# A change to a kernel

A Trainium2 kernel in raw Bass. Each change is traced through the code before it is run; then its result is given, and at the end why.

## The inputs

From the reference program:

~~~python
D_MODEL = 1024
BATCH = 1
SEQ = 1024
DEPTH = 2
GRID_W = 64
Q_BLOCK = 128
HEAD_DIM = 64
EPS = 1e-6
ROPE_THETA = 10000.0
A_HEADS = 8
A_KV_HEADS = 2
A_GROUPS = A_HEADS // A_KV_HEADS
A_Q = A_HEADS * HEAD_DIM
A_KV = A_KV_HEADS * HEAD_DIM
A_OUT = A_Q
B_HEADS = 8
B_NOPE = 64
B_ROPE = 32
B_V = 64
B_Q_LORA = 256
B_KV_LORA = 128
B_OUT = B_HEADS * B_V
C_HEADS = 16
C_KV_HEADS = 4
C_GROUPS = C_HEADS // C_KV_HEADS
C_Q = C_HEADS * HEAD_DIM
C_KV = C_KV_HEADS * HEAD_DIM
WINDOW = 128
EVEN_IN = A_Q + 2 * A_KV + A_OUT + B_Q_LORA + B_KV_LORA + B_ROPE + B_OUT
EVEN_MIX = A_OUT + B_OUT
ODD_IN = C_Q + 2 * C_KV + C_Q
ODD_MIX = C_Q
N_EVEN = (DEPTH + 1) // 2
N_ODD = DEPTH // 2
DEPTH_2 = 1
CHUNK = 64
D_MIX = D_MODEL
D_LRU = D_MIX // 2
LRU_BLOCKS = 8
LRU_BLOCK = D_LRU // LRU_BLOCKS
CONV_WIDTH = 4
LRU_C = 8.0
GLA_HEADS = 4
GLA_DV = (D_MIX - D_LRU) // GLA_HEADS
GLA_DK = GLA_DV // 2
GLA_K = GLA_HEADS * GLA_DK
GLA_V = GLA_HEADS * GLA_DV
GATE_RANK = 16
GATE_TAU = 16.0
def setup_inputs(seed=0):
    out = dict(first_inputs(seed))
    for name, value in second_inputs(seed + 1).items():
        if name != "x":
            out[name + "_2"] = value
    return out
def setup_inputs(seed=0):
    import zlib
    import numpy as np
    out = dict(_drawn_inputs(seed))
    spreads = {}
    factors = {'norm_w': 8.0,
     'a_q_norm': 8.0,
     'a_k_norm': 8.0,
     'b_q_lora_norm': 8.0,
     'b_kv_lora_norm': 8.0,
     'c_sink': 8.0,
     'norm1_2': 2.899,
     'lru_ba_2': 36.326,
     'lru_bi_2': 32.542,
     'gla_b_alpha_2': 8.0,
     'gla_norm_2': 6.818,
     'norm2_2': 4.29,
     'final_norm_2': 7.767,
     'conv_b_2': 3.217}
    for name, (base, spread) in spreads.items():
        noise = np.random.default_rng([zlib.crc32(name.encode()), seed]).standard_normal(out[name].shape)
        drawn = base * np.exp(spread * noise) if base else spread * noise
        out[name] = __import__('jax').numpy.asarray(drawn.astype(out[name].dtype))
    for name, factor in factors.items():
        out[name] = (out[name] * factor).astype(out[name].dtype)
    return out
~~~

## The kernel

This version passes the check below. Parts that the changes do not touch are left out, as marked.

~~~python
from contextlib import ExitStack
import numpy as np
import concourse.bass as bass
from concourse import mybir
F32 = mybir.dt.float32
F32R = mybir.dt.float32r
ALU = mybir.AluOpType
ACT = mybir.ActivationFunctionType
AX_X = mybir.AxisListType.X
P = 128
SEQ = 1024
DM = 1024
TT = SEQ // P
DT = DM // P
# ... lines 15 to 17 left out
GRID_W = 64
# ... lines 19 to 30 left out
E_Q, E_K, E_V, E_GA, E_CQ, E_CKV, E_KR, E_GB = 0, 512, 640, 768, 1280, 1536, 1664, 1696
O_Q, O_K, O_V, O_G = 0, 1024, 1280, 1536
S_LX, S_LG, S_Q, S_K, S_V, S_G, S_Z = 0, 512, 1024, 1280, 1536, 2048, 2560
def shape_constants():
# ... lines 35 to 43 left out
    row, col = tok // GRID_W, tok % GRID_W
# ... lines 45 to 47 left out
    at = angles(tok, B_ROPE)
# ... lines 49 to 56 left out
    at, where = 0, {}
# ... lines 58 to 61 left out
class Signal:
    def __init__(self, sem, known):
        self.sem, self.known, self.n, self.values = sem, known, 0, {}
    def up(self, *key, by=1):
        self.n += by
        self.values[key] = self.n
        return self.sem, by
    def landed(self, *key):
        return self.up(*key, by=16)
    def at(self, *key):
        return self.sem, (1 if self.known is None else self.known[key])
    def all_so_far(self):
        return self.sem, self.n
    def steps(self, *names):
        return [Step(self, name) for name in names]
# ... lines 77 to 79 left out
    def up(self, *key):
        return self.chain.up(self.name, *key)
    def at(self, *key):
        return self.chain.at(self.name, *key)
def rows(i, n=P):
    return slice(i * n, (i + 1) * n)
def halves(h):
    return slice(h * HALF, (h + 1) * HALF)
def build(nc, d, where, known):
    pe, act, dve, pool, sp = nc.tensor, nc.scalar, nc.vector, nc.gpsimd, nc.sync
    ctx = ExitStack()
    signals = {}
    def signal(name):
        signals[name] = Signal(ctx.enter_context(nc.semaphore(name)), known[name] if known else None)
        return signals[name]
    BASE = 16512
    def place(name, kb, shape, dt=F32):
        return nc.alloc_sbuf_tensor_at(name, shape, dt, offset=BASE + int(kb * 1024))
# ... lines 98 to 100 left out
    ps = ctx.enter_context(nc.psum_tensor("ps", [P, 8, HALF], F32))
    def pair(b, r=slice(0, P)):
        return ps[r, b:b + 2, :].rearrange("p b n -> p (b n)")
    MOD = place("MOD", 0, [P, 48])
    COLA = place("COLA", 0.25, [P, P])
    COLB = place("COLB", 0.75, [P, 48])
    GS = place("GS", 1.0, [P, 2, DT])
    ONEC = place("ONEC", 1.0625, [P, 1])
    CS = place("CS", 1.09375, [P, DT])
    MS, SR, RC, RC2 = (place(n, 1.125 + 0.03125 * i, [P, TT]) for i, n in enumerate(("MS", "SR", "RC", "RC2")))
    GAINS = place("GAINS", 1.25, [P, DT])
    QKG = place("QKG", 1.28125, [P, 5])
    S1 = place("S1", 1.3125, [P, TT])
    SML = place("SML", 1.34375, [P, 2, 3, TT])
    NM, RS, RI, MX, ES = (place(n, 1.53125 + 0.03125 * i, [P, 4]) for i, n in enumerate(("NM", "RS", "RI", "MX", "ES")))
# ... lines 116 to 118 left out
    IDENT = place("IDENT", 2.0625, [P, P])
# ... lines 120 to 123 left out
    X = place("X", 3, [P, DT, SEQ])
    SQX = place("SQX", 35, [P, 3, SEQ])
    MIX = place("MIX", 79.5, [P, DT, SEQ])
    T1 = place("T1", 111.5, [P, 2, SEQ])
# ... lines 128 to 130 left out
    HH = place("HH", 143.5, [P, DT, SEQ], F32R)
    HL = place("HL", 175.5, [P, DT, SEQ], F32R)
    class Stage:
        def __init__(self, x, squares, high, low):
            self.x, self.sq, self.high, self.low = x, squares, high, low
    FIRST = Stage(X, SQX, HH, HL)
    LAST = Stage(place("XF", 143.5, [P, DT, SEQ]), place("SQF", 67.25, [P, 3, SEQ]), None, None)
    class Tile:
        def __init__(self, pieces, kt=DT, m=P, gone="act", own=None, stacked=False):
            self.pieces, self.kt, self.m, self.gone, self.own, self.stacked = pieces, kt, m, gone, own, stacked
            self.out = 2 * m if stacked else m
    tiles = []
    def tile(*args, **more):
        tiles.append(Tile(*args, **more))
        return len(tiles) - 1
# ... lines 146 to 151 stand in the diff
            return WR[:, s, 0:w.kt, 0:w.m], WH[:, s, 0:w.kt, 0:w.m], WH[:, s, 0:w.kt, w.m:w.out]
        return w.own or tuple(x[:, s, 0:w.kt, 0:w.m] for x in (WR, WH, WL))
# ... lines 154 to 175 stand in the diff
    def pool_low(t):
        raw, high, low = places(t)
        pool.wait_ge(*w_high.at(t))
        pool.tensor_tensor(low[:, :, :], raw[:, :, :], high[:, :, :].bitcast(F32), ALU.subtract).then_inc(*w_low.up(t))
    def pe_feature(t, k, high, low):
        s, w = t % 2, tiles[t]
# ... lines 182 to 194 stand in the diff
        return last
    def pe_tile(t, high, low, made=None, beside=None):
        for k in range(tiles[t].kt):
            if made:
                pe.wait_ge(*made(k))
            pe_feature(t, k, high, low)
            if beside:
                beside(k)
    def pe_tile_freeing(t, high, low, freed):
        for k in range(tiles[t].kt):
            last = pe_feature(t, k, high, low)
            if k < tiles[t].kt - 1:
                last.then_inc(*freed.up(k))
    def pe_two_tiles(first, second, high, low, made):
        for k in range(DT - 2):
            pe.wait_ge(*made(k))
            pe_feature(first, k, high, low)
            pe_feature(second, k, high, low)
        for t in (first, second):
# ... lines 214 to 224 stand in the diff
    EVEN_QK = [tile(cols(even_in, E_Q + i * P)) for i in QK_ORDER]
    EVEN_GATES = [tile(cols(even_in, c0 + i * P)) for i in range(4) for c0 in (E_GA, E_GB)]
    EVEN_PROJ = EVEN_LAT + [EVEN_V, EVEN_KR] + EVEN_QK + EVEN_GATES
    uq = d["b_w_uq"][0].rearrange("(k p) (h e) -> p k h e", p=P, e=B_NOPE + B_ROPE)
    def nope(i):
        def pieces(dst):
            v = dst.rearrange("p k (h e) -> p k h e", h=2)
            return [(v[:, k, :, :], uq[:, k, 2 * i:2 * i + 2, 0:B_NOPE]) for k in range(2)]
        return pieces
    def ropes(i):
        def pieces(dst):
            v = dst.rearrange("p k (h e) -> p k h e", h=4)
            return [(v[:, k, :, :], uq[:, k, 4 * i:4 * i + 4, B_NOPE:]) for k in range(2)]
        return pieces
    B_PARTS = [("n", 0), ("k", 0), ("r", 0), ("r", 1), ("n", 1), ("k", 1), ("n", 2), ("k", 2), ("n", 3), ("k", 3)]
    uk = d["b_w_uk"][0].rearrange("c h e -> c (h e)")
    B_PROJ = [tile(cols(uk, i * P), kt=1) if part == "k" else tile((nope if part == "n" else ropes)(i), kt=2)
              for part, i in B_PARTS]
# ... lines 243 to 254 left out
    def act_two_tiles(first):
        act_high(first)
        act_high(first + 1)
    sq_made, sq_summed = signal("sq_made"), signal("sq_summed")
    tok_summed, ms_made, sr_made, rc_made = signal("tok_summed"), signal("ms_made"), signal("sr_made"), signal("rc_made")
    spread_made, spread_turned = signal("spread_made"), signal("spread_turned")
    def act_square(n, f, buffer=None, gain=1.0, made=sq_made, summed=sq_summed, at=FIRST):
# ... lines 262 to 264 left out
        act.activation(buffer[:, f % 2, :], at.x[:, f, :], ACT.Square, scale=gain).then_inc(*made.up(n, f))
# ... lines 266 to 281 left out
    def pe_stay_awake(n, bank):
        for _ in range(n):
            pe.matmul(ps[:, bank, 0:P], IDENT[:, :], IDENT[:, :], start=True, stop=True)
    def pe_token_sums(n, bank, buffer=SQX, summed=sq_summed, by_halves=True):
# ... lines 286 to 299 left out
    def dve_spread(n, rc, at=FIRST, spot=None):
        spot = at.sq[:, 0, :] if spot is None else spot
        dve.wait_ge(*rc_made.at(n))
        for h in range(2):
            dve.tensor_copy(spot[:, halves(h)].rearrange("p (t n) -> p t n", t=4),
                            rc[:, 4 * h:4 * h + 4].unsqueeze(2).to_broadcast([P, 4, P])).then_inc(*spread_made.up(n, h))
    def pe_spread(n, at=FIRST, spot=None, bank=6):
        spot = at.sq[:, 0, :] if spot is None else spot
        for t in range(TT):
            if t % 4 == 0:
                pe.wait_ge(*spread_made.at(n, t // 4))
            last = pe.transpose(pair(bank)[:, rows(t)], spot[:, rows(t)], IDENT[:, :])
        last.then_inc(*spread_turned.up(n))
    n_scaled, n_high, n_low = signal("n_scaled"), signal("n_high"), signal("n_low")
    def dve_normalize(n, gain, shift, turned=None, at=FIRST, plain=None):
        dve.wait_ge(*spread_turned.at(turned or n))
        for f in range(DT + 1):
# ... lines 317 to 323 left out
            if f:
                p = f - 1
                dve.wait_ge(*n_high.at(n, p))
                dve.scalar_tensor_tensor(at.low[:, p, :], T1[:, p % 2, :], shift[:, p:p + 1] if shift is not None else 0.0,
                                         at.high[:, p, :].bitcast(F32), ALU.add, ALU.subtract).then_inc(*n_low.up(n, p))
    def act_normalize(n, shift, beside={}, at=FIRST, plain=None):
        for f in range(DT):
            if f in beside:
                beside[f]()
            act.wait_ge(*n_scaled.at(n, f))
            act.activation(at.high[:, f, :], T1[:, f % 2, :], ACT.Identity,
                           bias=shift[:, f:f + 1] if shift is not None else 0.0).then_inc(*n_high.up(n, f))
# ... lines 336 to 338 left out
    def act_split_mix(n, mix):
        for f in range(DT):
            act.activation(HH[:, f, :], mix(f), ACT.Copy).then_inc(*m_high.up(n, f))
    def dve_split_mix(n, mix):
        for f in range(DT):
            dve.wait_ge(*m_high.at(n, f))
            dve.tensor_tensor(HL[:, f, :], mix(f), HH[:, f, :].bitcast(F32), ALU.subtract).then_inc(*m_low.up(n, f))
    def dve_last_residual(t, gate=None, at=FIRST):
        f = DT - 1
        dve.wait_ge(*w_used.at(t))
        for h in range(2):
            dve.scalar_tensor_tensor(at.x[:, f, halves(h)], ps[:, 2 * (t % 2) + h, :], gate[:, f:f + 1] if gate is not None else 1.0,
                                     at.x[:, f, halves(h)], ALU.mult, ALU.add).then_inc(*(ev_dve.up(t) if h else ev_dve.up(t, 0)))
    def dve_residual(t, f, gate=None, at=FIRST):
        dve.wait_ge(*w_used.at(t))
        dve.scalar_tensor_tensor(at.x[:, f, :], pair(2 * (t % 2)), gate[:, f:f + 1] if gate is not None else 1.0, at.x[:, f, :],
                                 ALU.mult, ALU.add).then_inc(*ev_dve.up(t))
    def act_out_tiles(ts, n, more=None, at=FIRST):
        for f, t in enumerate(ts):
            if f + 1 < DT:
                act_high(t + 1)
# ... lines 360 to 365 left out
        for h in range(2):
            act.wait_ge(*(ev_dve.at(t) if h else ev_dve.at(t, 0)))
            act_last_square(n, h, at=at)
# ... lines 369 to 378 stand in the diff
    rows_b = [("q_lora", d["b_q_lora_norm"], 2), ("kv_lora", d["b_kv_lora_norm"], 1),
              ("conv_w", d["conv_w_2"], 16), ("conv_b", d["conv_b_2"], 4), ("lru_ba", d["lru_ba_2"], 4),
              ("lru_bi", d["lru_bi_2"], 4), ("lambda", d["lru_lambda_2"], 4),
              ("b_alpha", d["gla_b_alpha_2"], 2), ("gla_norm", d["gla_norm_2"], 1)]
    col, packs = {}, []
    for pack, columns, of in ((PACKA, COLA, rows_a), (PACKB, COLB, rows_b)):
        r0 = 0
        for name, src, n in of:
            flat = src.rearrange(("a b c -> (a b c)", "a b -> (a b)", "a -> a")[3 - len(src.shape)])
            packs.append((pack[r0:r0 + n, :], flat.rearrange("(r p) -> r p", p=P)))
            col[name] = columns[:, r0:r0 + n]
            r0 += n
    for j, name in enumerate(("a_q_norm", "a_k_norm")):
        for h in range(2):
# ... lines 393 to 405 stand in the diff
    def sp_mod_rows(n):
        (layer, part), k = MOD_PARTS[n // DT], n % DT
        if n >= 2:
            sp.wait_ge(*mk_used.at(n - 2))
        sp.dma_start(MKW[:, n % 2, :], d["ada_w"][layer, rows(k), part * DM:(part + 1) * DM]).then_inc(*mk_loaded[n % 2].landed(n))
    def dve_mod_rows(n):
        k = n % DT
        w, c = MKW[:, n % 2, :], CS[:, k:k + 1]
# ... lines 414 to 421 left out
    def pe_mod_sums(m):
        pe.wait_ge(*mk_used.at(DT * m + DT - 1))
        if m:
            pe.wait_ge(*mod_made.at("part", m - 1))
        for i in range(DT):
            last = pe.matmul(ps[:, 6, i:i + 1], MKA[:, rows(i)], ONEC[:, 0:1], start=True, stop=True)
        last.then_inc(*mk_summed.up(m))
    def dve_mod_part(m):
        layer, part = MOD_PARTS[m]
        c = slice(24 * layer + 8 * part, 24 * layer + 8 * part + 8)
        dve.wait_ge(*mk_summed.at(m))
        dve.tensor_tensor(MOD[:, c], ps[:, 6, 0:DT], col["ada_b"][:, c], ALU.add).then_inc(*mod_made.up("part", m))
        if part == 1:
            dve.wait_ge(*mod_made.at("part", m))
            dve_mod_gain(layer)
    def dve_mod_gain(layer):
        dve.scalar_tensor_tensor(GS[:, layer, :], MOD[:, 24 * layer + 8:24 * layer + 16], 1.0,
# ... lines 439 to 565 stand in the diff
    VFA = place("VFA", 75, [P, SEQ])
    RG0, COSA, RSQ = place("RG0", 79.5, [P, 2, SEQ]), place("COSA", 87.5, [P, SEQ]), place("RSQ", 91.5, [P, 2, SEQ])
    SINA, RT2, RWD = place("SINA", 99.5, [P, SEQ]), place("RT2", 103.5, [P, SEQ]), place("RWD", 107.5, [P, SEQ])
    BLK = place("BLK", 43.5, [P, P])
    COSB, SINB = place("COSB", 111.5, [P, SEQ]), place("SINB", 115.5, [P, SEQ])
    LAT, SQ2, WDL = place("LAT", 3, [P, 3, SEQ]), place("SQ2", 15, [P, 3, SEQ]), place("WDL", 27, [P, 2, SEQ])
    CQH, CQL = place("CQH", 35, [P, 2, SEQ], F32R), place("CQL", 15, [P, 2, SEQ], F32R)
    CKH, CKL = place("CKH", 23, [P, 1, SEQ], F32R), place("CKL", 27, [P, 1, SEQ], F32R)
    KRR = place("KRR", 31, [P, SEQ])
    tables_in = signal("tables_in")
    rope_mm, rope_turned = signal("rope_pe").steps("mm", "turned")
    rope_swapped = [signal("rope_swapped0"), signal("rope_swapped1")]
    rope_copied, rope_sr = signal("rope_act").steps("copied", "sr")
    rope_ms, rope_rc, rope_spread, rope_parts, rope_added, rope_done = signal("rope_dve").steps(
        "ms", "rc", "spread", "parts", "added", "done")
    va_turned, va_copied, krs_high, krs_low = signal("va_turned"), signal("va_copied"), signal("krs_high"), signal("krs_low")
    lat_summed, lat_turned = signal("lat_pe").steps("summed", "turned")
    lat_copied, lat_sr, lat_high = signal("lat_act").steps("copied", "sr", "high")
    lat_ms, lat_rc, lat_spread, lat_scaled, lat_low = signal("lat_dve").steps("ms", "rc", "spread", "scaled", "low")
# ... lines 585 to 591 left out
    def sp_swap(r, src, dst, parts, width=16):
        for b in range(parts // width):
            sp.dma_start(dst[rows(b, width), :], src[rows(b ^ 1, width), :]).then_inc(*rope_swapped[r % 2].landed(r, b))
# ... lines 595 to 611 stand in the diff
                sp.wait_ge(*evicted(EVEN_KR))
                sp_swap(KR, RG0[:, (KR + 1) % 2, :], RT2, B_ROPE)
                sp.wait_ge(*lat_low.at(2))
            for n in MOD_ROWS.get(j, ()):
# ... lines 616 to 624 left out
    def act_rope_copy(t, r, gain, rows_=slice(0, P), square=True, G=None):
        g = (G if G is not None else RG0)[rows_, (r + 1) % 2, :]
        act.wait_ge(*w_used.at(t))
        if not square:
            act.activation(g, pair(2 * (t % 2), rows_), ACT.Copy, scale=gain).then_inc(*ev_act.up(t))
            return
        act.activation(g, pair(2 * (t % 2), rows_), ACT.Copy, scale=gain).then_inc(*rope_copied.up(r))
        act.activation(RSQ[rows_, r % 2, :], pair(2 * (t % 2), rows_), ACT.Square).then_inc(*ev_act.up(t))
# ... lines 633 to 652 left out
    def dve_rope_add(r, dst, cos, sin, rows_=slice(0, P)):
# ... lines 654 to 657 left out
        dve.tensor_tensor(dst, t2, g, ALU.add).then_inc(*rope_added.up(r))
# ... lines 659 to 663 left out
    def pe_latent_sums(c):
        pe.wait_ge(*ev_act.at(EVEN_LAT[c]))
        for n in range(TT):
            last = pe.matmul(ps[:, 4 + c, n:n + 1], SQ2[:, c, rows(n)], ONEC[:, 0:1], start=True, stop=True)
        last.then_inc(*lat_summed.up(c))
# ... lines 669 to 673 left out
    def pe_even_proj():
        def beside(j, k):
            r = j - 7
            if k == 3 and 0 <= r < 5:
# ... lines 678 to 681 left out
                pe.wait_ge(*ev_act.at(EVEN_QK[r]))
# ... lines 683 to 688 left out
            if (j, k) in LOOKS:
                i = LOOKS.index((j, k))
                if i == 0:
                    pe.wait_ge(*q_high.at("A", 1, 1))
# ... lines 693 to 704 stand in the diff
                pe_latent_turn(1)
            elif j == 5:
                pe.wait_ge(*lat_scaled.at(1))
                pe.wait_ge(*ev_act.at(EVEN_V))
                for n in range(TT):
                    last = pe.transpose(pair(4)[:, rows(n)], VFA[:, rows(n)], IDENT[:, :])
                last.then_inc(*va_turned.up())
            elif 7 <= j < 12:
                pe_rope_turn(j - 7)
# ... lines 714 to 721 stand in the diff
            act.activation(SML[:, n, 1, :], SML[:, n, 0, :], ACT.Sqrt).then_inc(*lat_sr.up(n))
    def act_latent_highs():
        for j, hi in enumerate((CQH[:, 0, :], CQH[:, 1, :], CKH[:, 0, :])):
# ... lines 725 to 737 stand in the diff
            elif j == 5:
                act_latent_highs()
            elif 7 <= j < 12:
# ... lines 741 to 750 left out
                act_a_query(1)
            elif j == 17:
                act.wait_ge(*mk_summed.at(3))
# ... lines 754 to 764 stand in the diff
                act.activation(RWD[0:B_ROPE, :], pair(2 * (t % 2), slice(B_ROPE, 2 * B_ROPE)), ACT.Copy).then_inc(
                    *kr_moved.up())
# ... lines 767 to 771 left out
            else:
                i = j - 10
                act.wait_ge(*(rope_added.at(3) if i < 2 else rope_done.at(4)))
                act_evict(t, MIX[:, i // 2 + 4 * (i % 2), :], ACT.Silu)
    def pool_even_proj():
        for t in EVEN_PROJ:
            pool_low(t)
        pool.wait_ge(*w_low.at(EVEN_PROJ[-1]))
# ... lines 780 to 785 left out
    def dve_latent_sums():
        dve.wait_ge(*lat_summed.at(1))
        dve.tensor_copy(S1[:, :], ps[:, 5, 0:TT]).then_inc(*lat_ms.up("second"))
        dve.wait_ge(*lat_ms.at("second"))
        dve.tensor_tensor(S1[:, :], ps[:, 4, 0:TT], S1[:, :], ALU.add).then_inc(*lat_ms.up("both"))
        dve.wait_ge(*lat_ms.at("both"))
        dve.tensor_scalar(SML[:, 0, 0, :], S1[:, :], 1.0 / B_QL, EPS, ALU.mult, ALU.add).then_inc(*lat_ms.up(0))
# ... lines 793 to 801 left out
        for j, (hi, lo, gain) in enumerate(((CQH[:, 0, :], CQL[:, 0, :], col["q_lora"][:, 0:1]),
                                            (CQH[:, 1, :], CQL[:, 1, :], col["q_lora"][:, 1:2]),
                                            (CKH[:, 0, :], CKL[:, 0, :], col["kv_lora"][:, 0:1]))):
# ... lines 805 to 894 left out
    QN, KN, QR = place("QN", 143.5, [P, 4, SEQ]), place("KN", 159.5, [P, 4, SEQ]), place("QR", 175.5, [P, 2, SEQ])
# ... lines 896 to 916 left out
    def act_query(D, h, piece):
# ... lines 918 to 924 left out
        else:
            src, at = QR[rows(h % 4, 32), h // 4, :], rope_parts_of(h)[piece - 3]
# ... lines 927 to 932 left out
    def rest_query(eng, D, h, piece):
# ... lines 934 to 943 left out
        else:
            src, parts = QR[rows(h % 4, 32), h // 4, :], rope_parts_of(h)
# ... lines 946 to 1042 left out
    def act_dense(D, beside=None):
        g = D.tag
        for s in range(N + 6):
# ... lines 1046 to 1054 left out
            if s < N:
# ... lines 1056 to 1058 left out
                act.activation(D.PR[:, s % 3, :], pair(2 * (s % 2)), ACT.Exp, bias=NM[:, c],
                               accum_out=RS[:, c]).then_inc(*e_done.up(g, s))
# ... lines 1061 to 1151 left out
    def pe_t_scores(D, u, k):
        g = D.tag
        passes = [D.passes(u, e) for e in range(2)]
        steps = [(n, e) for e in range(2) for n in range(len(passes[0]))]
        if k == 0:
            steps = sorted(steps)
# ... lines 1158 to 1249 left out
    def add_t_part(eng, D, u, k):
        g = D.tag
        eng.wait_ge(*t_exp.at(g, u, k, 1))
        if k == 1:
# ... lines 1254 to 1257 left out
            first = D.PT[:, 0, :, :]
        else:
# ... lines 1260 to 1262 left out
            first = D.SUM[u % 2][:, :, :]
# ... lines 1264 to 1425 left out
    def pe_b_proj():
        pe.wait_ge(*uv_low.at())
        for i, t in enumerate(B_PROJ):
# ... lines 1429 to 1435 left out
            high, low = (CKH, CKL) if B_PARTS[i][0] == "k" else (CQH, CQL)
# ... lines 1437 to 1440 left out
    def act_b_proj():
        for i, t in enumerate(B_PROJ):
            part, n = B_PARTS[i]
# ... lines 1444 to 1476 left out
    def dve_b_proj():
        for r in range(2):
            g, dst = BG[:, (r + 1) % 2, :], QR[:, r, :]
# ... lines 1480 to 1562 left out
    O_SUMS = {FIVE: ((0, 0), (0, 1), ALU.add), TWO: ((1, 0), (1, 1), ALU.add), ONE: ((0, 0), (1, 1), ALU.add),
              SEVEN: ((0, 1), (1, 1), ALU.subtract), SIX: ((1, 0), (0, 0), ALU.subtract)}
    O_PLAIN = {THREE: (0, 0), FOUR: (1, 1)}
# ... lines 1566 to 1576 left out
    O_WS = [place(f"O_WS{i}", kb + 2, [P, DT // 2, P]) for i, kb in enumerate(O_SLOT)]
    GST = place("GST", 51, [P, 2, SEQ])
    O_RSUM = {THREE: O_S3R[:, :, :], SIX: O_RAW[:, K1, T_2], FOUR: O_RAW[:, K2, T_1], ONE: O_RAW[:, K2, T_2], SEVEN: O_RAW[:, K1, T_1]}
    O_X = {THREE: (O_S3[:, 0], O_S3[:, 1]), FIVE: (HH[:, K2, T_2], HL[:, K2, T_2]), TWO: (HH[:, K1, T_1], HL[:, K1, T_1]),
# ... lines 1581 to 1647 left out
    def pe_odd_product(q):
        j, o = O_STEPS[q]
        bank = q % 8
# ... lines 1651 to 1657 left out
        high, low = O_X[o]
# ... lines 1659 to 1687 left out
    def act_odd_weight(q):
        j, o = O_STEPS[q]
        if o in O_SUMS:
            act.wait_ge(*od_wsum.at(q))
            src = O_WS[q % ORING][:, :, :]
        else:
# ... lines 1694 to 1699 left out
            src = od_block(j, *O_PLAIN[o])
# ... lines 1701 to 1764 left out
    def pool_odd_low(q):
        j, o = O_STEPS[q]
        pool.wait_ge(*od_whigh.at(q))
        src = O_WS[q % ORING][:, :, :] if o in O_SUMS else od_block(j, *O_PLAIN[o])
# ... lines 1769 to 1839 left out
            dve.tensor_scalar(SP8[:, 6, :], SP8[:, 6, :], 1.0 / (2 * k + 1), None, ALU.add).then_inc(*soft.up("sum", k))
# ... lines 1841 to 1877 left out
    C_RS, C_RI, C_NM = (place(n, 117.5 + 0.03125 * i, [P, 2, 4]) for i, n in enumerate(("C_RS", "C_RI", "C_NM")))
# ... lines 1879 to 1947 left out
        last = len(O_STEPS)
# ... lines 1949 to 2020 left out
    def act_c_raise(g, p, e):
# ... lines 2022 to 2027 left out
        act.activation(C_PR[g % 2][:, hd, c0:WIN + 1], C_SB[:, hd, c0:WIN + 1], ACT.Exp, bias=C_NM[:, g % 2, hd:hd + 1],
                       scale=-1.0, accum_out=C_RS[:, g % 2, hd:hd + 1]).then_inc(*c_raised.up(g, p, e))
# ... lines 2030 to 2115 left out
    def act_odd_out():
        act.wait_ge(*c_mixed.at(NG - 1))
        act_split_mix(1, mix_of)
        def gained(f, h=None):
            gain = col["final_norm"][:, f:f + 1]
# ... lines 2121 to 2176 left out
        dve_spread(2, RC, spot=SQX[:, 1, :])
        dve.wait_ge(*gains_made.at())
    VT, SS, VG = place("VT", 3, [P, TT, GLA_V]), place("SS", 19, [P, 2, NCH, P]), place("VG", 19, [P, 4, SEQ])
    ZT, INS, LA0 = place("ZT", 35, [P, SEQ]), place("INS", 39, [P, SEQ]), place("LA0", 43, [P, SEQ])
    BD, LX, QG = place("BD", 47, [P, 4, 2, P]), place("LX", 51, [P, 2, SEQ + 3]), place("QG", 51, [P, 2, SEQ])
    CV, RG, INV, AG, E2 = (place(n, 59.25 + 4 * i, [P, SEQ]) for i, n in enumerate(("CV", "RG", "INV", "AG", "E2")))
    IG = place("IG", 103.5, [P, SEQ])
    GATE = place("GATE", 71.25, [P, 2, SEQ])
# ... lines 2185 to 2294 left out
    def pe_second_proj():
# ... lines 2296 to 2315 left out
        first, second = S_PROJ[0], S_PROJ[1]
# ... lines 2317 to 2431 left out
    def dve_evict_scaled(j):
        t = S_PROJ[j]
        dst, scale = (GATE[:, j % 2, :], 1.0) if j >= 13 else (QG[:, j - 11, :], Q_SCALE) if j >= 11 else (VG[:, j - 7, :], 1.0) \
# ... lines 2435 to 2598 left out
        act_out_tiles(S_OUT, 3, more, at=LAST)
# ... lines 2600 to 2615 left out
        dve_last_residual(t, at=LAST)
# ... lines 2617 to 2689 left out
    def act_weight_high(j, o):
        q = at_use(j, o)
        if is_sum(j, o):
            act.wait_ge(*ws_sum.at(q))
            src = WSR[:, q % RING, :, :]
        else:
# ... lines 2696 to 2698 left out
            src = w_block(*plain_block(j, o))
        act.activation(WSH[:, q % RING, :, :], src, ACT.Copy).then_inc(*ws_high.up(q))
    def pool_weight_low(j, o):
        q = at_use(j, o)
        src = WSR[:, q % RING, :, :] if is_sum(j, o) else w_block(*plain_block(j, o))
# ... lines 2704 to 2778 left out
    def pe_ffn_out(j, n, first=True, last=True):
# ... lines 2780 to 2838 left out
        for i, dst in enumerate({M3: (CG[:, N2], CU[:, N2]), M5: (CG[:, N1],), M2: (CU[:, N1],)}[o]):
# ... lines 2840 to 2932 left out
    def dve_add(j, name, after, dst, a, b, op=ALU.add, copied=None, waits=()):
# ... lines 2934 to 2940 left out
        bank = [ps[:, b, :] for b in range(4)]
# ... lines 2942 to 3163 left out
~~~

## The check

Each version is built for the chip and then run in the instruction-level simulator with its race detector on. The run must end, and the outputs must be finite and agree with the reference within bounds. A version can fail by a data race, a semaphore race, a deadlock, NaN or inf, wrong values, a read of memory that it has not written, or a refusal by the build. The simulator fills memory that was never written with NaN and refuses most reads of bytes that still belong to an earlier tile. The race detector takes semaphore waits and drains, with what follows from them, as order. Queue order serves between TensorE's matmuls and transposes, except in the row-tile case below; on another engine it does not order a compute instruction's write after an earlier compute instruction's read, whatever the distance. It also counts as data races, when nothing orders them, two engines on one PSUM bank and 32-partition quadrant, reads included; two matmuls from different row tiles of one tiling mode into one bank and quadrant; and two Pool instructions in which different Q7 cores both read or both write the same 16 partitions, the cores being counted from each operand's start partition. A wait on an engine's compute instruction covers its earlier compute instructions. Most reads of SBUF or PSUM bytes last written under another tensor's name are refused, padding included.

## Change 1, to the kernel above

~~~diff
--- before.py
+++ after.py
@@ -146,6 +146,8 @@
     def cols(w, c0, m=P):
         v = w.rearrange("(k p) n -> p k n", p=P)
         return lambda dst: [(dst, v[:, :, c0:c0 + m])]
+    def bank_of(t):
+        return 4 if t == 2 else 2 * (t % 2)
     def places(t):
         s, w = t % 2, tiles[t]
         if w.stacked:
@@ -154,22 +156,25 @@
     def own_places(name, *kbs):
         return tuple(place(f"{name}{i}", kb, [P, DT, P], F32 if i == 0 else F32R)[:, :, :] for i, kb in enumerate(kbs))
     w_loaded = [signal("w_loaded0"), signal("w_loaded1")]
+    third_in = signal("third_in")
     w_high, w_low, w_used = signal("w_high"), signal("w_low"), signal("w_used")
     ev_act, ev_dve = signal("ev_act"), signal("ev_dve")
     def evicted(t):
         return (ev_act if tiles[t].gone == "act" else ev_dve).at(t)
+    def w_in(t):
+        return third_in if t == 2 else w_loaded[t % 2]
     def sp_weights(t):
-        if t >= 2:
+        if t > 2:
             sp.wait_ge(*w_low.at(t - 2))
         raw, _, _ = places(t)
         for dst, src in tiles[t].pieces(raw):
-            sp.dma_start(dst, src).then_inc(*w_loaded[t % 2].landed(t))
+            sp.dma_start(dst, src).then_inc(*w_in(t).landed(t))
     def act_high(t):
         raw, high, _ = places(t)
-        user = t - 2
+        user = t - 2 if t > 2 else -1
         while user >= 0 and tiles[user].own:
             user -= 2
-        act.wait_ge(*w_loaded[t % 2].at(t))
+        act.wait_ge(*w_in(t).at(t))
         if user >= 0:
             act.wait_ge(*w_used.at(user))
         act.activation(high[:, :, :], raw[:, :, :], ACT.Copy).then_inc(*w_high.up(t))
@@ -182,13 +187,13 @@
         _, wh, wl = places(t)
         if k == 0:
             pe.wait_ge(*w_low.at(t))
-            if t >= 2:
+            if t > 2:
                 pe.wait_ge(*evicted(t - 2))
         both = WH[:, s, 0:w.kt, 0:w.out]
         terms = ((both, high), (both, low)) if w.stacked else ((wh, high), (wh, low), (wl, high))
         for n, (wt, x) in enumerate(terms):
             for h in range(2):
-                last = pe.matmul(ps[0:w.out, 2 * s + h, :], wt[:, k, :], x[:, k, halves(h)],
+                last = pe.matmul(ps[0:w.out, bank_of(t) + h, :], wt[:, k, :], x[:, k, halves(h)],
                                  start=(k == 0 and n == 0), stop=(k == w.kt - 1 and n == len(terms) - 1))
         if k == w.kt - 1:
             last.then_inc(*w_used.up(t))
@@ -214,11 +219,23 @@
             for k in range(DT - 2, DT):
                 pe.wait_ge(*made(k))
                 pe_feature(t, k, high, low)
+    def pe_three_tiles(high, low, made, before):
+        ts = range(3)
+        for k in range(DT - 1):
+            before(k)
+            pe.wait_ge(*made(k))
+            for t in ts:
+                pe_feature(t, k, high, low)
+        before(DT - 1)
+        pe.wait_ge(*made(DT - 1))
+        for t in (1, 0, 2):
+            pe_feature(t, DT - 1, high, low)
     def act_evict(t, dst, func=ACT.Copy, scale=1.0):
         act.wait_ge(*w_used.at(t))
         act.activation(dst, pair(2 * (t % 2), slice(0, tiles[t].out)), func, scale=scale).then_inc(*ev_act.up(t))
     even_in, odd_in, second_in = d["even_w_in"][0], d["odd_w_in"][0], d["w_in_2"][0]
-    EVEN_LAT = [tile(cols(even_in, E_CQ + i * P)) for i in range(3)]
+    LAT_THIRD = own_places("LAT_THIRD", 35, 39, 43)
+    EVEN_LAT = [tile(cols(even_in, E_CQ + i * P), own=LAT_THIRD if i == 2 else None) for i in range(3)]
     EVEN_V = tile(cols(even_in, E_V))
     EVEN_KR = tile(cols(even_in, E_KR, B_ROPE), m=B_ROPE, gone="dve", stacked=True)
     QK_ORDER = (4, 0, 1, 2, 3)
@@ -369,10 +386,10 @@
             if more:
                 more(DT - 1, h)
     XIN = place("XIN", 47, [P, TT, DM])
-    AWK, ACK = place("AWK", 79.5, [P, 4, 2 * DM]), place("ACK", 145.5, [P, 2 * DM])
-    XN = place("XN", 175.5, [P, DT, SEQ])
+    AWC, ACK = place("AWC", 79.5, [P, 4, DT, 2 * P]), place("ACK", 47, [P, 2, 2 * P])
+    SQJ, RC_SPOT, RCS = place("SQJ", 143.5, [P, 2, SEQ]), place("RC_SPOT", 151.5, [P, SEQ]), place("RCS", 203.5, [P, SEQ])
     MKW, MKA = place("MKW", 3, [P, 2, DM]), place("MKA", 11, [P, DM])
-    PACKA, PACKB = place("PACKA", 143.5, [P, P]), place("PACKB", 144, [P, P])
+    PACKA, PACKB = place("PACKA", 155.5, [P, P]), place("PACKB", 2.9375 + 48.0625, [P, P])
     rows_a = [("c", d["c"], 8), ("norm_w", d["norm_w"], 16), ("ada_b", d["ada_b"], 48),
               ("final_norm", d["final_norm"], 8), ("norm1", d["norm1_2"], 8), ("norm2", d["norm2_2"], 8),
               ("final2", d["final_norm_2"], 8)]
@@ -393,13 +410,13 @@
             packs.append((PACKB[r0 + j:r0 + j + 1, h * HD:(h + 1) * HD], d[name]))
         col[name] = COLB[:, r0 + j:r0 + j + 1]
     ident_in, packs_in = signal("ident_in"), signal("packs_in")
-    x_in = [signal("x_in0"), signal("x_in1")]
     awk_loaded = [signal(f"awk_loaded{i}") for i in range(4)]
-    act_scaled = signal("act_scaled")
-    awk_used, ack_summed, sums_made, xn_made = signal("awk_used"), signal("ack_summed"), signal("sums_made"), signal("xn_made")
+    awk_used, ack_summed, sums_made = signal("awk_used"), signal("ack_summed"), signal("sums_made")
     packs_clear, packs_turned, cols_copied, cs_made = (signal("packs_clear"), signal("packs_turned"), signal("cols_copied"),
                                                        signal("cs_made"))
-    x_turned, x_copied, x_spilled, x_back = signal("x_turned"), signal("x_copied"), signal("x_spilled"), signal("x_back")
+    x_turned, x_spilled, x_back = signal("x_turned"), signal("x_spilled"), signal("x_back")
+    x_copied_act, rcs_made = signal("x_copied_act").steps("x", "rcs")
+    x_copied_dve = signal("x_copied_dve")
     mk_loaded = [signal("mk_loaded0"), signal("mk_loaded1")]
     mk_used, mk_summed, mod_made = signal("mk_used"), signal("mk_summed"), signal("mod_made")
     MOD_PARTS = [(0, 2), (1, 0), (1, 1), (1, 2)]
@@ -439,127 +456,172 @@
                                  col["norm_w"][:, 8 * layer:8 * layer + 8], ALU.add, ALU.mult).then_inc(
             *mod_made.up(layer, "gain"))
         dve.wait_ge(*mod_made.at(layer, "gain"))
+    BY_PE, BY_ACT = 4, (3, 5)
+    def x_copied(f):
+        return (x_copied_act if f in BY_ACT else x_copied_dve).at(f)
+    def sp_pack(pack):
+        for i, (dst, src) in enumerate(packs):
+            if (i < len(rows_a)) == (pack == 0):
+                sp.dma_start(dst, src).then_inc(*packs_in.landed(i))
+    def sp_mod_columns(f):
+        if f < 4:
+            sp.wait_ge(*awk_loaded[f].at("x", f))
+        else:
+            sp.wait_ge(*ack_summed.at(f - 4))
+        for part in range(2):
+            src = d["ada_w"][0, :, part * DM + f * P:part * DM + (f + 1) * P].rearrange("(k p) n -> p k n", p=P)
+            sp.dma_start(AWC[:, f % 4, :, rows(part)], src).then_inc(*awk_loaded[f % 4].landed(f, part))
     def sp_start():
         sp.dma_start(IDENT[:, :], const("ident")).then_inc(*ident_in.landed())
-        for i in range(2):
-            sp.dma_start(XIN[:, 4 * i:4 * i + 4, :], d["x"][0].rearrange("(t p) n -> p t n", p=P)[:, 4 * i:4 * i + 4, :]).then_inc(
-                *x_in[i].landed())
-        sp.wait_ge(*packs_clear.at())
-        for i, (dst, src) in enumerate(packs):
-            sp.dma_start(dst, src).then_inc(*packs_in.landed(i))
-        for k in range(DT):
-            if k >= 4:
-                sp.wait_ge(*awk_used.at(k - 4))
-            sp.dma_start(AWK[:, k % 4, :], d["ada_w"][0, rows(k), 0:2 * DM]).then_inc(*awk_loaded[k % 4].landed(k))
+        for i in range(4):
+            sp.dma_start(XIN[:, 2 * i:2 * i + 2, :], d["x"][0].rearrange("(t p) n -> p t n", p=P)[:, 2 * i:2 * i + 2, :]).then_inc(
+                *awk_loaded[i].landed("x", i))
+        sp.wait_ge(*packs_clear.at("a"))
+        sp_pack(0)
+        for t in range(3):
+            sp_weights(t)
+            sp_mod_columns(t)
+        sp_mod_columns(3)
+        sp.wait_ge(*packs_clear.at("b"))
+        sp_pack(1)
+        for f in range(4, DT):
+            sp_mod_columns(f)
+    def pe_start_turn(f):
+        if f >= 3:
+            pe.wait_ge(*x_copied(f - 3))
+        for t in range(TT):
+            if f == 0 and t % 2 == 0:
+                pe.wait_ge(*awk_loaded[t // 2].at("x", t // 2))
+            last = pe.transpose(pair(2 * (f % 3))[:, rows(t)], XIN[:, t, rows(f)], IDENT[:, :])
+        last.then_inc(*x_turned.up(f))
+    def pe_mod_columns(f):
+        if f >= 2:
+            pe.wait_ge(*mod_made.at(0, "sum", f - 2))
+        if f >= BY_PE:
+            pe.wait_ge(*awk_used.at(f, DT - 1))
+            for part in range(2):
+                last = pe.matmul(ps[:, 6 + f % 2, 2 * f + part:2 * f + part + 1], ACK[:, f % 2, rows(part)], ONEC[:, 0:1], start=True,
+                                 stop=True)
+        else:
+            if f == 0:
+                pe.wait_ge(*cs_made.at())
+                pe.wait_ge(*rcs_made.at())
+            pe.wait_ge(*awk_loaded[f % 4].at(f, 1))
+            for part in range(2):
+                for k in range(DT):
+                    last = pe.matmul(ps[:, 6 + f % 2, 2 * f + part:2 * f + part + 1], AWC[:, f % 4, k, rows(part)], CS[:, k:k + 1],
+                                     start=(k == 0), stop=(k == DT - 1))
+        last.then_inc(*ack_summed.up(f))
     def pe_start():
         pe.wait_ge(*ident_in.at())
+        pe_start_turn(0)
+        pe_start_turn(1)
+        pe.wait_ge(*packs_in.at(len(rows_a) - 1))
+        pe.transpose(ps[:, 6, 0:P], PACKA[:, :], IDENT[:, :]).then_inc(*packs_turned.up("a"))
+        for f in range(2, 5):
+            pe_start_turn(f)
+        pe.wait_ge(*cols_copied.at("a"))
+        pe_spread(0, spot=RC_SPOT)
+        for f in range(5, DT):
+            pe_start_turn(f)
+        for f in range(DT):
+            pe.wait_ge(*x_copied(f))
+        pe_mod_columns(0)
+        pe_stay_awake(10, 0)
+        pe_mod_columns(1)
+        pe_stay_awake(10, 0)
+    def pe_packs():
+        pe.wait_ge(*mod_made.at(0, "sum", DT - 1))
         pe.wait_ge(*packs_in.at(len(packs) - 1))
-        pe.transpose(ps[:, 4, 0:P], PACKA[:, :], IDENT[:, :])
-        pe.transpose(ps[:, 4, P:2 * P], PACKB[:, :], IDENT[:, :]).then_inc(*packs_turned.up())
-        for i in range(2):
-            pe.wait_ge(*x_in[i].at())
-        for f in range(DT):
-            if f >= 2:
-                pe.wait_ge(*x_copied.at(f - 2))
-            for t in range(TT):
-                last = pe.transpose(pair(2 * (f % 2))[:, rows(t)], XIN[:, t, rows(f)], IDENT[:, :])
-            last.then_inc(*x_turned.up(f))
-            if f == 3:
-                pe_spread(0)
-        pe.wait_ge(*cols_copied.at())
-        pe.wait_ge(*x_copied.at(DT - 1))
-        pe_stay_awake(10, 0)
-        for half in range(2):
-            pe.wait_ge(*awk_used.at(DT - 1, half))
-            for m in range(8 * half, 8 * half + 8):
-                last = pe.matmul(ps[:, 4, m:m + 1], ACK[:, rows(m)], ONEC[:, 0:1], start=True, stop=True)
-            last.then_inc(*ack_summed.up(half))
-        pe_stay_awake(20, 0)
+        pe.transpose(ps[:, 7, 0:P], PACKB[:, :], IDENT[:, :]).then_inc(*packs_turned.up("b"))
+    def act_start_copy(f):
+        act.wait_ge(*x_turned.at(f))
+        act.activation(X[:, f, :], pair(2 * (f % 3)), ACT.Copy).then_inc(*x_copied_act.up(f))
     def act_start():
         for t in range(TT):
-            act.wait_ge(*x_in[t // 4].at())
+            act.wait_ge(*awk_loaded[t // 2].at("x", t // 2))
             if t >= 2:
                 act.wait_ge(*sums_made.at(t - 2))
-            act.activation(SQX[:, t % 2, :], XIN[:, t, :], ACT.Square, accum_out=S1[:, t:t + 1]).then_inc(*sums_made.up(t))
-            if t == 2:
-                act.wait_ge(*cols_copied.at())
-                act.activation(CS[:, :], col["c"], ACT.Silu).then_inc(*cs_made.up())
+            act.activation(SQJ[:, t % 2, :], XIN[:, t, :], ACT.Square, accum_out=S1[:, t:t + 1]).then_inc(*sums_made.up(t))
         act_root(0)
-        for f in range(DT):
-            act.wait_ge(*x_turned.at(f))
-            act.activation(X[:, f, :], pair(2 * (f % 2)), ACT.Copy).then_inc(*x_copied.up(f))
-    def dve_row_block(k):
-        dve.wait_ge(*awk_loaded[k % 4].at(k))
-        if k:
-            dve.wait_ge(*awk_used.at(k - 1))
-        w, c = AWK[:, k % 4, :], CS[:, k:k + 1]
-        if k == 0:
-            dve.tensor_scalar(ACK[:, :], w, c, None, ALU.mult).then_inc(*awk_used.up(k))
-        elif k < DT - 1:
-            dve.scalar_tensor_tensor(ACK[:, :], w, c, ACK[:, :], ALU.mult, ALU.add).then_inc(*awk_used.up(k))
-        else:
-            for half in range(2):
-                n = slice(half * DM, (half + 1) * DM)
-                dve.scalar_tensor_tensor(ACK[:, n], w[:, n], c, ACK[:, n], ALU.mult, ALU.add).then_inc(*awk_used.up(k, half))
-    def dve_scaled(f):
-        dve.wait_ge(*x_copied.at(f))
-        dve.tensor_tensor(XN[:, f, :], X[:, f, :], pair(6), ALU.mult).then_inc(*xn_made.up(f))
+        act.wait_ge(*cols_copied.at("a"))
+        act.activation(CS[:, :], col["c"], ACT.Silu).then_inc(*cs_made.up())
+        act_start_copy(3)
+        act.wait_ge(*spread_turned.at(0))
+        act.activation(RCS[:, :], pair(6), ACT.Copy).then_inc(*rcs_made.up())
+        act_high(0)
+        act_start_copy(5)
+    def dve_start_copy(f):
+        dve.wait_ge(*x_turned.at(f))
+        dve.tensor_copy(X[:, f, :], pair(2 * (f % 3))).then_inc(*x_copied_dve.up(f))
+    def dve_mod_sum(f):
+        dve.wait_ge(*awk_loaded[f % 4].at(f, 1))
+        if f == BY_PE:
+            dve.wait_ge(*x_turned.at(DT - 1))
+        elif f >= BY_PE + 2:
+            dve.wait_ge(*ack_summed.at(f - 2))
+        for k in range(DT):
+            w, c = AWC[:, f % 4, k, :], CS[:, k:k + 1]
+            if k:
+                dve.wait_ge(*awk_used.at(f, k - 1))
+                dve.scalar_tensor_tensor(ACK[:, f % 2, :], w, c, ACK[:, f % 2, :], ALU.mult, ALU.add).then_inc(*awk_used.up(f, k))
+            else:
+                dve.wait_ge(*cs_made.at())
+                dve.tensor_scalar(ACK[:, f % 2, :], w, c, None, ALU.mult).then_inc(*awk_used.up(f, k))
     def dve_start():
         dve.memset(ONEC[:, :], 1.0)
-        dve.memset(PACKA[:, :], 0.0)
-        dve.memset(PACKB[:, :], 0.0).then_inc(*packs_clear.up())
-        dve.wait_ge(*packs_turned.at())
-        dve.tensor_copy(COLA[:, :], ps[:, 4, 0:P])
-        dve.tensor_copy(COLB[:, :], ps[:, 4, P:P + 48]).then_inc(*cols_copied.up())
-        dve.wait_ge(*cs_made.at())
-        dve_row_block(0)
-        dve_row_block(1)
+        dve.memset(PACKA[:, :], 0.0).then_inc(*packs_clear.up("a"))
+        dve_start_copy(0)
+        dve_start_copy(1)
         dve.wait_ge(*sums_made.at(TT - 1))
         dve.tensor_scalar(MS[:, :], S1[:, :], 1.0 / DM, EPS, ALU.mult, ALU.add).then_inc(*ms_made.up(0))
-        dve_row_block(2)
+        dve.wait_ge(*packs_turned.at("a"))
+        dve.tensor_copy(COLA[:, :], ps[:, 6, 0:P]).then_inc(*cols_copied.up("a"))
+        dve_start_copy(2)
         dve.wait_ge(*sr_made.at(0))
         dve.reciprocal(RC[:, :], SR[:, :]).then_inc(*rc_made.up(0))
-        dve_spread(0, RC)
-        for k in range(3, 6):
-            dve_row_block(k)
-        dve.wait_ge(*spread_turned.at(0))
+        dve_spread(0, RC, spot=RC_SPOT)
+        for f in (4, 6, 7):
+            dve_start_copy(f)
+        dve.memset(PACKB[:, :], 0.0).then_inc(*packs_clear.up("b"))
+    def dve_scaled(f):
+        m = slice(f, f + DT + 1, DT)
+        dve.wait_ge(*ack_summed.at(f))
+        dve.tensor_tensor(MOD[:, m], ps[:, 6 + f % 2, 2 * f:2 * f + 2], col["ada_b"][:, m], ALU.add).then_inc(*mod_made.up(0, "sum", f))
+        dve.wait_ge(*mod_made.at(0, "sum", f))
+        dve.scalar_tensor_tensor(GS[:, 0, f:f + 1], MOD[:, DT + f:DT + f + 1], 1.0, col["norm_w"][:, f:f + 1], ALU.add,
+                                 ALU.mult).then_inc(*mod_made.up(0, "gain", f))
+        dve.wait_ge(*mod_made.at(0, "gain", f))
+        dve.wait_ge(*x_copied(f))
+        if f == 0:
+            dve.wait_ge(*rcs_made.at())
+        if f >= 2:
+            dve.wait_ge(*n_low.at(0, f - 2))
+        dve.scalar_tensor_tensor(T1[:, f % 2, :], X[:, f, :], GS[:, 0, f:f + 1], RCS[:, :], ALU.mult, ALU.mult).then_inc(
+            *n_scaled.up(0, f))
+    def dve_lower(f):
+        dve.wait_ge(*n_high.at(0, f))
+        dve.scalar_tensor_tensor(HL[:, f, :], T1[:, f % 2, :], MOD[:, f:f + 1], HH[:, f, :].bitcast(F32), ALU.add,
+                                 ALU.subtract).then_inc(*n_low.up(0, f))
+    def dve_modulate():
         dve_scaled(0)
-        dve_row_block(6)
         dve_scaled(1)
-        dve_row_block(7)
-        dve_scaled(2)
-        dve.wait_ge(*ack_summed.at(1))
-        dve.tensor_tensor(MOD[:, 0:16], ps[:, 4, 0:16], col["ada_b"][:, 0:16], ALU.add).then_inc(*mod_made.up(0, "sum", "first"))
-        dve.wait_ge(*mod_made.at(0, "sum", "first"))
-        dve_mod_gain(0)
-    def dve_modulate():
-        for f in range(DT + 1):
-            if f < DT and f % 2:
-                if f >= 2:
-                    dve.wait_ge(*n_low.at(0, f - 2))
-                dve.wait_ge(*xn_made.at(f))
-                dve.tensor_scalar(T1[:, f % 2, :], XN[:, f, :], GS[:, 0, f:f + 1], MOD[:, f:f + 1], ALU.mult,
-                                  ALU.add).then_inc(*n_scaled.up(0, f))
-            if f:
-                p = f - 1
-                dve.wait_ge(*n_high.at(0, p))
-                dve.tensor_tensor(HL[:, p, :], T1[:, p % 2, :], HH[:, p, :].bitcast(F32), ALU.subtract).then_inc(
-                    *n_low.up(0, p))
-            if f + 3 < DT:
-                dve_scaled(f + 3)
+        dve_lower(0)
+        for f in range(2, DT):
+            dve_scaled(f)
+            dve_lower(f - 1)
+            if f + 2 in range(BY_PE, DT):
+                dve_mod_sum(f + 2)
+        dve_lower(DT - 1)
+        dve.wait_ge(*packs_turned.at("b"))
+        dve.tensor_copy(COLB[:, :], ps[:, 7, 0:48]).then_inc(*cols_copied.up("b"))
+        dve.wait_ge(*cols_copied.at("b"))
     def act_modulate():
-        act.wait_ge(*mod_made.at(0, "gain"))
         for f in range(DT):
-            if f % 2 == 0:
-                if f >= 2:
-                    act.wait_ge(*n_low.at(0, f - 2))
-                act.wait_ge(*xn_made.at(f))
-                act.activation(T1[:, 0, :], XN[:, f, :], ACT.Identity, bias=MOD[:, f:f + 1],
-                               scale=GS[:, 0, f:f + 1]).then_inc(*act_scaled.up(f))
-                act.wait_ge(*act_scaled.at(f))
-            else:
-                act.wait_ge(*n_scaled.at(0, f))
-            act.activation(HH[:, f, :], T1[:, f % 2, :], ACT.Copy).then_inc(*n_high.up(0, f))
+            act.wait_ge(*n_scaled.at(0, f))
+            act.activation(HH[:, f, :], T1[:, f % 2, :], ACT.Identity, bias=MOD[:, f:f + 1]).then_inc(*n_high.up(0, f))
+            if f < 2:
+                act_high(f + 1)
     QKA = place("QKA", 47, [P, 5, SEQ])
     VA = place("VA", 67, [P, TT, P])
     KRS = place("KRS", 71, [P, SEQ], F32R)
@@ -595,17 +657,15 @@
     def swap_landed(r, parts, width=16):
         return rope_swapped[r % 2].at(r, parts // width - 1)
     def sp_even_proj():
-        sp_weights(EVEN_PROJ[0])
-        sp_weights(EVEN_PROJ[1])
-        sp_weights(EVEN_PROJ[2])
-        sp.wait_ge(*x_copied.at(DT - 1))
+        for f in range(DT):
+            sp.wait_ge(*x_copied(f))
         sp.dma_start(d["spill"], X[:, :, :]).then_inc(*x_spilled.landed(0))
         for j, t in enumerate(EVEN_PROJ):
             if 0 < j < len(EVEN_PROJ) - 2:
                 sp_weights(t + 2)
             if j == 0:
-                sp.wait_ge(*ack_summed.at(1))
                 sp.wait_ge(*n_low.at(0, DT - 1))
+                sp.wait_ge(*w_used.at(2))
                 for i, (dst, n) in enumerate(((COSA, "cosA"), (SINA, "sinA"), (BLK, "blk64"), (COSB, "cosB"), (SINB, "sinB"))):
                     sp.dma_start(dst[:, :], const(n)).then_inc(*tables_in.landed(i))
             if j == 5:
@@ -693,12 +753,20 @@
                     pe.wait_ge(*t_rest.at("A", 0, "key"))
                     pe.wait_ge(*rope_done.at(4))
                 pe_t_look(A, 0, i)
-        pe_two_tiles(EVEN_PROJ[0], EVEN_PROJ[1], HH, HL, lambda k: n_low.at(0, k))
+        def before(k):
+            for f in {0: (2,), DT - 1: ()}.get(k, (k + 2,)):
+                if f < DT:
+                    pe_mod_columns(f)
+            if k == DT - 1:
+                pe_packs()
+        pe_three_tiles(HH, HL, lambda k: n_low.at(0, k), before)
         for j, t in enumerate(EVEN_PROJ):
-            if j > 1:
+            if j > 2:
                 pe_tile(t, HH, HL, beside=lambda k: beside(j, k))
-            if 1 <= j < 4:
-                pe_latent_sums(j - 1)
+            if j == 3:
+                pe.wait_ge(*ev_act.at(EVEN_LAT[2]))
+                for c in range(3):
+                    pe_latent_sums(c)
             elif j == 4:
                 pe.wait_ge(*tables_in.at(4))
                 pe_latent_turn(0)
@@ -714,8 +782,8 @@
     def act_latent(c):
         t = EVEN_LAT[c]
         act.wait_ge(*w_used.at(t))
-        act.activation(LAT[:, c, :], pair(2 * (t % 2)), ACT.Copy).then_inc(*lat_copied.up(c))
-        act.activation(SQ2[:, c, :], pair(2 * (t % 2)), ACT.Square).then_inc(*ev_act.up(t))
+        act.activation(LAT[:, c, :], pair(bank_of(t)), ACT.Copy).then_inc(*lat_copied.up(c))
+        act.activation(SQ2[:, c, :], pair(bank_of(t)), ACT.Square).then_inc(*ev_act.up(t))
     def act_latent_roots():
         for n in range(2):
             act.wait_ge(*lat_ms.at(n))
@@ -725,13 +793,16 @@
             act.wait_ge(*lat_scaled.at(j))
             act.activation(hi, LAT[:, j, :], ACT.Copy).then_inc(*lat_high.up(j))
     def act_even_proj():
-        act_two_tiles(EVEN_PROJ[0])
         act_modulate()
         act.wait_ge(*qk_gains.at())
+        act_high(3)
+        act.wait_ge(*x_spilled.at(0))
+        for c in (1, 0, 2):
+            act_latent(c)
         for j, t in enumerate(EVEN_PROJ):
-            if j == 0:
-                act_high(t + 2)
-            elif 1 < j < len(EVEN_PROJ) - 1:
+            if j < 3:
+                continue
+            if j < len(EVEN_PROJ) - 1:
                 act_high(t + 1)
             if j == 4:
                 act_latent_roots()
@@ -754,11 +825,7 @@
                 act_a_edge(0)
                 act.wait_ge(*w_low.at(EVEN_PROJ[16]))
                 act_t_wide(A, 0)
-            if j < 3:
-                if j == 0:
-                    act.wait_ge(*x_spilled.at(0))
-                act_latent(j)
-            elif j == 3:
+            if j == 3:
                 act_evict(t, VFA[:, :])
             elif j == 4:
                 act.wait_ge(*w_used.at(t))
~~~

### Trace

1. The diff, hunk by hunk.
- `bank_of`: tile 2 goes to PSUM banks 4 and 5.
- `third_in`/`w_in`, `sp_weights`, `act_high`, `pe_feature`: tile 2 gets its own load semaphore, and the `t > 2` guards change.
- `pe_three_tiles`, `LAT_THIRD` at 35, 39 and 43 KiB.
- Start buffers: `AWC` 79.5, `ACK` 47, `SQJ` 143.5, `RC_SPOT` 151.5, `RCS` 203.5, `PACKA` 155.5, `PACKB` 51.
- Semaphores: `x_in`, `act_scaled`, `xn_made` go; `x_copied` is split by engine.
- The start and modulate functions are rewritten; banks 6 and 7 hold the modulation sums.
- `sp_even_proj`, `pe_even_proj`, `act_latent`, `act_even_proj`: three tiles run first.

2. Space. `AWC` is 4*8*256*4 = 32 KiB, so 79.5 to 111.5; `XIN` ends at 79 and `T1` starts at 111.5. `RCS` ends at 207.5 KiB, where `HL` already ended: 16512 + 212480 = 228992 bytes, below 229376. `LAT_THIRD` covers 35 to 47, between `X` and `XIN`. Space holds.

3. Start order, for a cycle. PE: turns 0 and 1 need only DMAs; `packs_in.at(6)` needs `packs_clear` "a", DVE's second memset. Turns 3 and 4 need `x_copied(0)` and `(1)`, both DVE copies issued before DVE's `sums_made` wait. ACT's squares need only x. DVE then makes MS, waits for pack "a", copies `COLA`, copies tile 2 and waits for `sr_made`, which ACT gives through `act_root(0)`. `pe_spread` needs `cols_copied` "a" and DVE's spread. Turn 6 needs `x_copied(3)`, which ACT makes before waiting for the spread. ACT's `act_high(0)` waits for weight 0, which SP loads after pack "a"; then copy 5. PE waits for all eight copies only afterwards. No cycle.

4. Start PSUM. Turns use `pair(2 * (f % 3))`, banks 0 to 5, and turn f waits for copy f-3. Pack "a" lands in bank 6; `pe_spread` overwrites banks 6 and 7 after `cols_copied`. `pe_mod_columns(0)` waits for `rcs_made`, so ACT has finished reading 6 and 7. `pe_stay_awake(10, 0)` follows the eight `x_copied` waits. Closed.

5. Semaphore `awk_loaded[i]` now counts x (16), then two column parts (32, 48). Could a column DMA fill the x count? SP waits for `at("x", f)` before the first column DMA, and consumers wait for 48, the full sum of both parts. For f=4, SP waits for `ack_summed.at(0)`, and PE had waited for 48. The Trainium skill's DMA page warns of two in-flight DMAs sharing one count; here only the total is used. `packs_in`: pack "b" follows `packs_clear` "b", which follows DVE's `packs_turned` "a", so 112 was reached. Closed.

6. `XIN` reuse. `PACKB` (51 to 51.5) is cleared after DVE's copy 7, hence after `x_turned(7)`, and after `sums_made(7)`; both readers are finished. `ACK` (47 to 49) is first written by `dve_mod_sum(4)`, which waits for `x_turned.at(DT - 1)`. Its next use of a half, f=6, waits for `ack_summed(4)`. Closed.

7. `HH` over start buffers. `HH[:, 0:2]` is `SQJ`; ACT's write waits for `n_scaled(0, 0)`, after DVE's wait on `sums_made(7)`. `HH[:, 2]` is `RC_SPOT`, read by PE; ACT waited for `spread_turned`. `HH[:, 3]` holds `PACKA`, and ACT waited for `cols_copied` "a".

8. `RCS` is exactly `HL[:, 7, :]`. Does `dve_lower(7)` overwrite it while `dve_scaled` reads? Queue order on DVE would not serve. But `dve_lower(7)` waits for `n_high(0, 7)`, ACT made that after `n_scaled(0, 7)`, and that increment sits on the last read of `RCS`, covering earlier ones. Ordered.

9. Values. PE columns f<4: sum over k of `AWC[:, f, k, part]` transposed times `CS[:, k]`, start at k=0; the two groups in a bank run one after the other, so the bank-wide clear harms no open partial sum. For f≥4 DVE forms the weighted sum and ones sum it over partitions. `slice(f, f + DT + 1, DT)` names f and f+8, matching shift and scale. `T1 = X * GS * RCS`, and both high and low add `MOD[:, f]`: the same normalization as before.

10. Modulate loop against PE. DVE does scaled 0, 1, lower 0; at f=2, `ack_summed(2)` comes from `before(0)`, which needs `mod_made` sum 0 and precedes the wait on `n_low(0)`. DVE then lowers 1 and forms mod sum 4. At f=4, `ack_summed(4)` comes from `before(2)`, after PE's k=1, needing `n_low(1)` and `awk_used(4, 7)`, both done. Mod sum 6 waits for SP's load behind `ack_summed(2)`. At f=7, `before(5)` follows k=4, and `n_low(4)` was made at f=5. PE's k=0 needs `w_low(2)`; ACT does `act_high(2)` after `n_high(1)`, free of PE's loop. `pe_packs` needs sum 7, already available at f=7. No cycle.

11. Banks 6 and 7 in that loop: column f waits for sum f-2, the last DVE read of its bank. `pe_packs` into bank 7 waits for sum 7. `T1[f % 2]` reuse waits for `n_low(f-2)`, itself after ACT's `n_high`. Closed.

12. Three tiles. `w_used` rises in order 1, 0, 2, and ACT evicts in that order. Tile 3 reuses banks 2, 3 after `evicted(1)`; tile 4 waits for `evicted(2)`, the third increment, so tile 0's reads are covered. `act_high(4)`: user 2 has `own`, so it steps to 0 and waits for `w_used(0)`. `sp_weights(4)` waits for `w_low(2)`; Pool made `w_low(0)` earlier on its queue, and a wait covers earlier instructions. Pool's low writes follow `w_high`, which followed `w_used`.

13. `LAT_THIRD` reuse. `BLK` at 43.5 falls in its low part: SP now has `sp.wait_ge(*w_used.at(2))`. `CQH` at 35 is written by ACT after its own wait on `w_used(2)`. The tables over `AWC` follow `n_low(0, 7)`, issued after DVE's sum 7 and after the PE reads that DVE waited for. `LAT` over `X` follows `x_spilled` and, through `w_used(1)`, all DVE reads.

14. Latent sums at j=3 write banks 4, 5, 6 after `ev_act` of tile 2; bank 6 was last read for sum 6, covered by PE's wait for sum 7. ACT's `act_high(3)` before evicting needs SP's load at j=1, behind `w_used(2)` and `w_low(1)`, neither dependent on later ACT work.

15. `COLB` is now ready only at the end of `dve_modulate`. Is a gain read earlier? The lines making `qk_gains`, and the caller of `dve_modulate`, are left out. The printed `COLB` reads, in the latent scaling, follow `lat_summed` and so come later.

16. Weighing: every printed hazard closes. The riskiest access is `HL[:, 7, :]` over `RCS`, closed by `dve.wait_ge(*n_high.at(0, f))`. What remains is unseen use of `COLB` or the old `x_copied`. The forecast is a pass.

Verdict before the run: it passes the check (chance of passing: 85 in 100).

### Result

The version passed the check. It also gave the right result on a Trainium2 chip.

## Why change 1 passed

A near version failed with a data race:

~~~text
PsumBankConflict: PSUM bank conflict (core 0): PE WRITE(ps) and the earlier DVE READ(ps) both use PSUM bank 6, partitions 0-31, and nothing orders them: the earlier instruction is DVE instruction #15 and engine PE is only synchronized with DVE instructions through #13.
Prior Instruction I-17319 : DVE TensorTensor wait:S[ack_summed]>=1 out=[dt.float32@MOD_49_set:[[48, 128], [8, 2]]] in=[dt.float32@ps_set+3072:[[4096, 128], [1, 2]], dt.float32@COLA_50_set+24:[[128, 128], [8, 2]]] op=AluOpType.add  update:S[mod_made]++1
[cut]
~~~

From that version to this one:

~~~diff
--- before.py
+++ after.py
@@ -172,5 +172,5 @@
     def act_high(t):
         raw, high, _ = places(t)
-        user = t - 2
+        user = t - 2 if t > 2 else -1
         while user >= 0 and tiles[user].own:
             user -= 2
@@ -496,8 +496,10 @@
         last.then_inc(*x_turned.up(f))
     def pe_mod_columns(f):
+        if f >= 2:
+            pe.wait_ge(*mod_made.at(0, "sum", f - 2))
         if f >= BY_PE:
             pe.wait_ge(*awk_used.at(f, DT - 1))
             for part in range(2):
-                last = pe.matmul(ps[:, 6, 2 * f + part:2 * f + part + 1], ACK[:, f % 2, rows(part)], ONEC[:, 0:1], start=True,
+                last = pe.matmul(ps[:, 6 + f % 2, 2 * f + part:2 * f + part + 1], ACK[:, f % 2, rows(part)], ONEC[:, 0:1], start=True,
                                  stop=True)
         else:
@@ -508,5 +510,5 @@
             for part in range(2):
                 for k in range(DT):
-                    last = pe.matmul(ps[:, 6, 2 * f + part:2 * f + part + 1], AWC[:, f % 4, k, rows(part)], CS[:, k:k + 1],
+                    last = pe.matmul(ps[:, 6 + f % 2, 2 * f + part:2 * f + part + 1], AWC[:, f % 4, k, rows(part)], CS[:, k:k + 1],
                                      start=(k == 0), stop=(k == DT - 1))
         last.then_inc(*ack_summed.up(f))
@@ -530,4 +532,5 @@
         pe_stay_awake(10, 0)
     def pe_packs():
+        pe.wait_ge(*mod_made.at(0, "sum", DT - 1))
         pe.wait_ge(*packs_in.at(len(packs) - 1))
         pe.transpose(ps[:, 7, 0:P], PACKB[:, :], IDENT[:, :]).then_inc(*packs_turned.up("b"))
@@ -585,5 +588,5 @@
         m = slice(f, f + DT + 1, DT)
         dve.wait_ge(*ack_summed.at(f))
-        dve.tensor_tensor(MOD[:, m], ps[:, 6, 2 * f:2 * f + 2], col["ada_b"][:, m], ALU.add).then_inc(*mod_made.up(0, "sum", f))
+        dve.tensor_tensor(MOD[:, m], ps[:, 6 + f % 2, 2 * f:2 * f + 2], col["ada_b"][:, m], ALU.add).then_inc(*mod_made.up(0, "sum", f))
         dve.wait_ge(*mod_made.at(0, "sum", f))
         dve.scalar_tensor_tensor(GS[:, 0, f:f + 1], MOD[:, DT + f:DT + f + 1], 1.0, col["norm_w"][:, f:f + 1], ALU.add,
@@ -613,4 +616,5 @@
         dve.wait_ge(*packs_turned.at("b"))
         dve.tensor_copy(COLB[:, :], ps[:, 7, 0:48]).then_inc(*cols_copied.up("b"))
+        dve.wait_ge(*cols_copied.at("b"))
     def act_modulate():
         for f in range(DT):
~~~

The place that could most easily break is the modulation-sum handoff. PE writes column f into PSUM while DVE still reads earlier sums. In the passing version even f goes to bank 6 and odd f to bank 7, through `6 + f % 2`. `pe.wait_ge(*mod_made.at(0, "sum", f - 2))` holds each write until DVE has read the bank's previous sum. Columns 0 and 1 wait for `rcs_made` instead, so ACT has finished with both banks.

The near version put every column in `ps[:, 6, ...]` with no such wait. The message names DVE's read of sum 0: it waits for `ack_summed` >= 1 and reads `ps_set+3072`, which is 6 * 512, over two columns. PE knew DVE only through #13, and the read is #15. The PE instruction is not named; likely it is the first matmul of `pe_mod_columns(1)`, which PE issues without waiting for DVE.

The deciding rule comes from the message and the Trainium skill's PSUM page: two engines may not be in one bank and 32-partition quadrant at once, even at different columns. That page reports wrong read data and `PSUM_COLLISION` on trn2; no chip run of the near version is shown.

The trace in hindsight. The forecast was right. Step 11 decided it: "column f waits for sum f-2, the last DVE read of its bank" is ordering the near version lacked. With the split over banks 6 and 7, which alone keeps column 1 apart from DVE's read of sum 0, and step 4's `rcs_made` wait, it covers columns 0 to 7. Step 10 shows that the added waits close no cycle. The recount agrees: `AWC` is 32 KiB, `HL` ends at 228992 bytes, and the seven pack "a" transfers give 112. Step 15 rested partly on left-out lines, the making of `qk_gains` and the caller of `dve_modulate`; the pass settles that doubt for the checker, and the chip's right result agrees.

To carry over. When small per-step sums are moved into a loop where PE writes PSUM while DVE reads it, check each write against the latest read of the same bank and quadrant, disjoint columns included, and find the semaphore wait that orders them.
